# A change to a kernel

A Trainium2 kernel in Tile. Each change is traced through the code before it is run; then its result is given, and at the end why.

## The inputs

From the reference program:

~~~python
D_MODEL = 1024
BATCH = 1
SEQ = 1024
DEPTH = 1
DEC_BATCH = 8
DEC_SEQ = 8
PAST_LEN = 8192
PAGE_SIZE = 128
PLE_DIM = 256
NORM_EPS = 1e-6
GLA_HEADS = 4
GLA_DK = 64
GLA_DV = 128
GLA_KEY = GLA_HEADS * GLA_DK
GLA_VAL = GLA_HEADS * GLA_DV
GLA_GATE_RANK = 16
GLA_GATE_TEMP = 16.0
GLA_CHUNK = 16
GDN_HEADS = 4
GDN_DK = 128
GDN_DV = 128
GDN_KEY = GDN_HEADS * GDN_DK
GDN_VAL = GDN_HEADS * GDN_DV
GDN_CHUNK = 64
CONV_WIDTH = 4
CONV_CH = 2 * GDN_KEY + GDN_VAL
IN_SPLITS = (GLA_KEY, GLA_KEY, GLA_VAL, GLA_GATE_RANK, GLA_VAL,
             CONV_CH, GDN_HEADS, GDN_HEADS, GDN_VAL,
             D_MODEL, D_MODEL)
IN_COLS = sum(IN_SPLITS)
kernel_name = "hybrid_gla_gated_deltanet_decode_step"
_drawn_inputs = setup_inputs
def setup_inputs(seed: int = 0) -> dict:
    key = jax.random.key(seed)
    ks = jax.random.split(key, 24)
    f32 = jnp.float32
    nrm = lambda k, shape, scale: jax.random.normal(k, shape, f32) * scale
    dt = jnp.exp(jax.random.uniform(ks[12], (DEPTH, GDN_HEADS), f32,
                                    minval=float(np.log(1e-3)), maxval=float(np.log(1e-1))))
    return {
        "x_prompt": nrm(ks[0], (BATCH, SEQ, D_MODEL), 1.0),
        "x_sample": nrm(ks[1], (DEC_BATCH, DEC_SEQ, D_MODEL), 1.0),
        "state_gla": nrm(ks[2], (DEPTH, DEC_BATCH, GLA_HEADS, GLA_DK, GLA_DV), 0.5),
        "state_gdn": nrm(ks[3], (DEPTH, DEC_BATCH, GDN_HEADS, GDN_DK, GDN_DV), 0.5),
        "state_conv": nrm(ks[4], (DEPTH, DEC_BATCH, CONV_WIDTH - 1, CONV_CH), 1.0),
        "p_prompt": nrm(ks[5], (DEPTH, BATCH, SEQ, PLE_DIM), 1.0),
        "p_sample": nrm(ks[6], (DEPTH, DEC_BATCH, DEC_SEQ, PLE_DIM), 1.0),
        "norm_w": 1.0 + nrm(ks[7], (DEPTH, D_MODEL), 0.02),
        "w_in": nrm(ks[8], (DEPTH, D_MODEL, IN_COLS), D_MODEL ** -0.5),
        "w_gla_gate": nrm(ks[9], (DEPTH, GLA_GATE_RANK, GLA_KEY), GLA_GATE_RANK ** -0.5),
        "b_gla_gate": nrm(ks[10], (DEPTH, GLA_KEY), 0.1),
        "gla_norm_w": 1.0 + nrm(ks[11], (DEPTH, GLA_DV), 0.02),
        "conv_w": nrm(ks[13], (DEPTH, CONV_WIDTH, CONV_CH), CONV_WIDTH ** -0.5),
        "gdn_a_log": jnp.log(jax.random.uniform(ks[14], (DEPTH, GDN_HEADS), f32, minval=1.0, maxval=16.0)),
        "gdn_dt_bias": dt + jnp.log(-jnp.expm1(-dt)),
        "gdn_norm_w": 1.0 + nrm(ks[15], (DEPTH, GDN_DV), 0.02),
        "w_up_gla": nrm(ks[16], (DEPTH, GLA_VAL, D_MODEL), GLA_VAL ** -0.5),
        "w_up_gdn": nrm(ks[17], (DEPTH, GDN_VAL, D_MODEL), GDN_VAL ** -0.5),
        "w_out": nrm(ks[18], (DEPTH, D_MODEL, D_MODEL), D_MODEL ** -0.5),
        "w_ple_gate": nrm(ks[19], (DEPTH, D_MODEL, D_MODEL), D_MODEL ** -0.5),
        "w_ple": nrm(ks[20], (DEPTH, PLE_DIM, D_MODEL), PLE_DIM ** -0.5),
        "final_norm_w": 1.0 + nrm(ks[21], (D_MODEL,), 0.02),
    }
def setup_inputs(seed=0):
    import zlib
    import numpy as np
    out = dict(_drawn_inputs(seed))
    spreads = {}
    factors = {}
    for name, (base, spread) in spreads.items():
        noise = np.random.default_rng([zlib.crc32(name.encode()), seed]).standard_normal(out[name].shape)
        drawn = base * np.exp(spread * noise) if base else spread * noise
        out[name] = __import__('jax').numpy.asarray(drawn.astype(out[name].dtype))
    for name, factor in factors.items():
        out[name] = (out[name] * factor).astype(out[name].dtype)
    return out
~~~

## The kernel

This version passes the check below. Parts that the changes do not touch are left out, as marked.

~~~python
from contextlib import ExitStack
import numpy as np
import concourse.bass as bass
import concourse.tile as tile
from concourse import mybir
from concourse._compat import with_exitstack
F32 = mybir.dt.float32
F32R = mybir.dt.float32r
U8 = mybir.dt.uint8
AF = mybir.ActivationFunctionType
ALU = mybir.AluOpType
PSUM = bass.MemoryType.PSUM
DRAM = bass.MemoryType.DRAM
P = 128
NP = 1024
NS = 64
T = NP + NS
CH = [(0, 384), (384, 384), (768, 320)]
EPS = 1e-6
NBLK = 34
Y1, Y2 = 1, 1
NWARM = 4
UW, HW = 1116, 544
ORDER = "g0 g1 q0 k0 g2 q1 k1 v0 g3 a0 a1 q2 k2 v1 a2 a3 q3 k3 v2 g4 g5 v3 b0 b1 b2 b3"
C_ID, C_TRI, C_TRB, C_SEG, C_NEG, C_NGS, C_MKS, C_SCN, C_SEL = 0, 128, 256, 384, 512, 640, 704, 768, 832
C_N = 840
V_NW, V_BG, V_GLA, V_GDN, V_FW, V_CW = 0, 8, 10, 11, 12, 20
V_N = 68
B_Q, B_K, B_GDN, B_ZA, B_ZB, B_GA, B_GB = 0, 2, 4, 16, 20, 24, 32
# ... lines 30 to 46 left out
class _Side:
    def __init__(self, units, banks):
        self.free_units, self.free_banks = units, banks
        self.tasks, self.blocked = [], False
    def spawn(self, gen):
        self.tasks.append([gen, 0])
    def tick(self):
        moved = False
        self.blocked = False
        for t in list(self.tasks):
            if t[1] > 0:
                t[1] -= 1
# ... lines 59 to 65 left out
            except StopIteration:
                self.tasks.remove(t)
                moved = True
        return moved
    def until(self, cond):
        while not cond():
            assert self.tick(), "the side tasks wait for each other"
    def units(self, n):
        while self.free_units < n or self.blocked:
            self.blocked = True
            yield -1
        self.free_units -= n
    def banks(self, n):
        while self.free_banks < n:
            yield -1
        self.free_banks -= n
@with_exitstack
def tile_hybrid_step(ctx: ExitStack, tc: tile.TileContext, xT, pT, wmain, wv0, wv1, wup, wout, wpg, wpl, wgate,
# ... lines 84 to 86 left out
    NU, NB = 18, 5
    cp = ctx.enter_context(tc.tile_pool(name="cp", bufs=1))
    xp = ctx.enter_context(tc.tile_pool(name="xp", bufs=1))
    wp = ctx.enter_context(tc.tile_pool(name="wp", bufs=2))
    up = ctx.enter_context(tc.tile_pool(name="up", bufs=NU))
    mp = ctx.enter_context(tc.tile_pool(name="mp", bufs=8 - NB, space=PSUM))
    rp = ctx.enter_context(tc.tile_pool(name="rp", bufs=NB, space=PSUM))
    dp = ctx.enter_context(tc.tile_pool(name="dp", bufs=1, space=DRAM))
    rec = ExitStack()
    kp = rec.enter_context(tc.tile_pool(name="kp", bufs=1))
    sd = _Side(NU, NB)
    def unit(name, dt=F32):
        return up.tile([P, UW], dt, tag="u", name=name)
    def half(name):
        return kp.tile([P, HW], F32, tag="half", name=name, bufs=4)
    def small(name):
        return kp.tile([P, P], F32, tag="sm", name=name, bufs=8)
    def col(name, w=NS):
        return kp.tile([P, NS], F32, tag="col", name=name, bufs=12)[:, 0:w]
    def tiny(name, w=9):
        return kp.tile([P, 18], F32, tag="tiny", name=name, bufs=32)[:, 0:w]
    def wide(name):
        return up.tile([P, 384], F32, tag="wide", name=name, bufs=4)
    def xtile(name, c, dt=F32R):
        return xp.tile([P, 8, CH[c][1]], dt, tag=("xa", "xa", "xb")[c], name=name, bufs=(4, 4, 2)[c])
    def rps(name):
        return rp.tile([P, 512], F32, tag="rp", name=name)
    def mps(name):
        return mp.tile([P, 512], F32, tag="mp", name=name)
    def ufree(n=1):
        sd.free_units += n
    def bfree(n=1):
        sd.free_banks += n
    mm = nc.tensor.matmul
    V, A, G, PE = nc.vector, nc.scalar, nc.gpsimd, nc.tensor
    load = nc.sync.dma_start
    wlist, wready, wraw = [], [], []
    def w_load(raw=False):
        if wlist:
            src, n, w, hw = wlist.pop(0)
            wr = unit("wrv") if raw else wp.tile([P, 1088], F32, tag="wr", name="wr")
            wr = wr[:, :n * w].rearrange("p (k n) -> p k n", n=w)
            load(wr, src)
            wraw.append((wr, n, w, hw))
    def w_split(eng=None, more=True):
        if wraw:
            wr, n, w, hw = wraw.pop(0)
            wh, wl = hw(n, w)
            A.copy(wh, wr)
            (eng or G).tensor_tensor(wl, wr, wh.bitcast(F32), op=ALU.subtract)
            wready.append((wh, wl))
            if more:
                w_load()
    def w_next():
        if not wready:
            w_split()
        r = wready.pop(0)
        return r
    def hw_main(n, w):
        return tuple(wp.tile([P, 1024], F32R, tag=t, name=t)[:, :n * w].rearrange("p (k n) -> p k n", n=w)
                     for t in ("wh", "wl"))
    def hw_unit(n, w):
        return tuple(unit(t, F32R)[:, :n * w].rearrange("p (k n) -> p k n", n=w) for t in ("wvh", "wvl"))
    def after(ins, before):
        tc.add_manual_dep(ins, before.name, mybir.DependencyInfo(mybir.DependencyClass.NoSync, mybir.DependencyReason.DATA),
                          reason="order on the engine")
    ones = cp.tile([P, P], F32, tag="ones", name="ones")
    V.memset(ones, 1.0)
    eps_t = cp.tile([P, 4], F32, tag="eps", name="eps_t")
    V.memset(eps_t[:, 0:1], EPS)
    V.memset(eps_t[:, 1:2], 1.0)
    eps_c, one_c = eps_t[:, 0:1], eps_t[:, 1:2]
    pc = cp.tile([P, V_N], F32, tag="pc", name="pc")
    acts = nc.scalar.preload_act_table_set("natural_log_exp_and_others").ins
    xr = []
    def x_load(c):
        o, w = CH[c]
        gs = []
        for k0, n in (((0, 6), (6, 2)), ((0, 2), (2, 2), (4, 2), (6, 2)), ((0, 3), (3, 3), (6, 2)))[c]:
            if c == 0:
                t = xtile(f"xr{c}{k0}", 2, F32).rearrange("p k w -> p (k w)")
            else:
                t = unit(f"xr{c}{k0}")
            tv = t[:, :n * w].rearrange("p (k w) -> p k w", k=n)
            for i in range(0, n, 2):
                m = min(2, n - i)
                load(tv[:, i:i + m], xT[k0 + i:k0 + i + m, :, o:o + w].rearrange("k p w -> p k w"))
            gs += [tv[:, k] for k in range(n)]
        xr.append(gs)
    xh, xl, xs = [], [], []
    def x_stat(c):
        o, w = CH[c]
        ps = rps(f"ssx{c}")
        ac = None
        for k in range(8):
            sq = wide(f"sqx{c}{k}")
            if c < 2 and k % 2:
                G.tensor_tensor(sq[:, :w], xr[c][k], xr[c][k], op=ALU.mult)
            else:
                A.activation(sq[:, :w], xr[c][k], AF.Square)
            if ac is None:
                ac = sq
            else:
                V.tensor_tensor(ac[:, :w], ac[:, :w], sq[:, :w], op=ALU.add)
        mm(ps[:, :w], ones, ac[:, :w], start=True, stop=True)
        rs = wide(f"rsx{c}")[:, :w]
        A.activation(rs, ps[:, :w], AF.Ln, bias=eps_c, scale=1.0 / 1024)
        A.activation(rs, rs, AF.Exp, scale=-0.5)
        xs.append(rs)
        return ac
    def x_raw(c):
        h_, l_ = xtile(f"xh{c}", c), xtile(f"xl{c}", c)
        xh.append(h_)
        xl.append(l_)
        for k in range(8):
            nw = pc[:, V_NW + k:V_NW + k + 1]
            A.mul(h_[:, k], xr[c][k], nw)
            V.scalar_tensor_tensor(l_[:, k], xr[c][k], nw, h_[:, k].bitcast(F32), op0=ALU.mult, op1=ALU.subtract)
    def x_norm(c):
        if c == len(xh):
            xh.append(xtile(f"xh{c}", c))
            xl.append(xtile(f"xl{c}", c))
        h_, l_ = xh[c], xl[c]
        for k in range(8):
            xn = xr[c][k]
            V.scalar_tensor_tensor(xn, xn, pc[:, V_NW + k:V_NW + k + 1], xs[c], op0=ALU.mult, op1=ALU.mult)
            A.copy(h_[:, k], xn)
            (G if k % 2 else V).tensor_tensor(l_[:, k], xn, h_[:, k].bitcast(F32), op=ALU.subtract)
    def prod(ps, w, ws, base, hi, lo, n, size=6, lo_last=False):
        wh, wl = ws
        seq, late = [], []
        for k in range(n):
            seq += [(wh[:, base + k], hi(k)), (wh[:, base + k], lo(k))]
            (late if lo_last else seq).append((wl[:, base + k], hi(k)))
        seq += late
        for i, (l_, r_) in enumerate(seq):
            mm(ps[:, :w], l_, r_, start=i == 0, stop=i == len(seq) - 1)
            if i % size == size - 1 and i < len(seq) - 1:
                sd.tick()
    def xprod(ps, c, ws, hh, ll, lo_last=False):
        prod(ps, CH[c][1], ws, 0, lambda k: hh[c][:, k], lambda k: ll[c][:, k], 8, lo_last=lo_last)
    def in_block(evac, name, chunks=(0, 1, 2), ws=None, lo_last=False):
        if ws is None:
            ws = w_next()
            w_split()
        for c in chunks:
            o, w = CH[c]
            ps = mps(f"in{name}_{c}")
            xprod(ps, c, ws, xh, xl, lo_last)
            evac(c, ps, o, w)
            sd.tick()
        return ws
    wm = lambda b: (wmain[b], 8, P, hw_main)
    wlist += [wm(B_Q), wm(B_K)] + [(wv0[i], 4, 272, hw_unit) for i in range(2)]
    wlist += [(wv1[i], 4, 264, hw_unit) for i in range(2)] + [wm(B_Q + 1), wm(B_K + 1)]
    items = ORDER.split()
    base = {"q": B_GDN, "k": B_GDN + 1, "v": B_GDN + 2, "a": B_ZA, "b": B_ZB, "g": B_GA}
    wlist += [wm(base[i[0]] + (3 if i[0] in "qkv" else 1) * int(i[1])) for i in items]
    sd.free_units -= 9
    load(pc, pcols)
    w_load()
    x_load(0)
    w_load()
    wz = wide("wz")
    V.memset(wz, 0.0)
    ps = mps("wz")
    for i in range(NWARM):
        mm(ps[:, :384], ones, wz, start=True, stop=True)
    w_load(True)
    w_load(True)
    with tc.issue_after(acts):
        w_split(more=False)
        x_raw(0)
    x_load(1)
    w_split(more=False)
    ac0 = x_stat(0)
    x_load(2)
    K = kp.tile([P, C_N], F32, tag="K", name="K")
    ident = K[:, C_ID:C_ID + P]
    tri = K[:, C_TRI:C_TRI + P]
    load(K, cst)
    rw = kp.tile([P, 8], F32, tag="rw", name="rw")
    load(rw, rows.broadcast_to([P, 8]))
    wg = kp.tile([P, 256], F32, tag="wg", name="wg")
    G.memset(wg, 0.0)
    load(wg[0:16, :], wgate)
    mk = kp.tile([P, P], U8, tag="mk", name="mk")
    mks = kp.tile([P, NS], U8, tag="mks", name="mks")
    neg = K[:, C_NEG:C_NEG + P]
    negs = K[0:NS, C_NGS:C_NGS + NS]
    sel = K[:, C_SEL:C_SEL + 8]
    cw = kp.tile([P, 48], F32, tag="cw", name="cw")
    nwh = kp.tile([P, 2], F32, tag="nwh", name="nwh")
    nea = kp.tile([P, 4], F32, tag="nea", name="nea")
    cvp = kp.tile([P, 12, 3], F32, tag="cvp", name="cvp")
    cvs = kp.tile([P, 12, 24], F32, tag="cvs", name="cvs")
    mh = cp.tile([P, 9], F32, tag="mh", name="mh")
    qa, ka = [None] * 2, [None] * 2
    vr = [[None] * 2 for _ in range(2)]
    vrs = kp.tile([P, 2, P], F32, tag="vrs", name="vrs")
    ab = kp.tile([P, 9, 8], F32, tag="ab", name="ab")
    bs = [None] * 2
    gas = [None] * 3
    done = set()
    def q_ev(hp, rs=None):
        if rs is not None:
            return lambda c, ps, o, w: V.scalar_tensor_tensor(qa[hp][:, o:o + w], ps[:, :w], 0.125, rs,
                                                              op0=ALU.mult, op1=ALU.mult)
        return lambda c, ps, o, w: A.mul(qa[hp][:, o:o + w], ps[:, :w], 0.125)
    def k_ev(hp, rs=None):
        if rs is not None:
            return lambda c, ps, o, w: V.tensor_tensor(ka[hp][:, o:o + w], ps[:, :w], rs, op=ALU.mult)
        return lambda c, ps, o, w: A.copy(ka[hp][:, o:o + w], ps[:, :w])
    def v_tiles(hf, whs, tts, dup, rs=None):
        n = (272, 264)[hf]
        for tt in tts:
            c = tt // 3
            s = slice(P * (tt % 3), P * (tt % 3) + P)
            ps = mps(f"v{tt}_{hf}")
            for k in range(8):
                a_, b_ = whs[k // 4]
                a_, b_ = a_[:, k % 4, :], b_[:, k % 4, :]
                h_, l_ = (xh[c][:, k, s], xl[c][:, k, s]) if tt < 8 else (dup[0][:, k], dup[1][:, k])
                mm(ps[:, :n], h_, a_, start=k == 0, stop=False)
                mm(ps[:, :n], l_, a_, start=False, stop=False)
                mm(ps[:, :n], h_, b_, start=False, stop=k == 7)
                if k in (2, 5):
                    sd.tick()
            if rs is not None:
                A.mul(vr[hf][tt // 4][:, (tt % 4) * 256:(tt % 4) * 256 + 256], ps[:, :256], rs[:, tt:tt + 1])
                A.mul(gas[tt // 4][:, (tt % 4) * P:(tt % 4) * P + 16], ps[:, 256:272], rs[:, tt:tt + 1])
                sd.tick()
                continue
            if tt < 8:
                A.copy(vr[hf][tt // 4][:, (tt % 4) * 256:(tt % 4) * 256 + 256], ps[:, :256])
            else:
                A.copy(vrs[0:NS, hf], ps[0:NS, 0:P])
                A.copy(vrs[NS:P, hf], ps[NS:P, P:256])
            if hf == 0:
                V.tensor_copy(gas[tt // 4][:, (tt % 4) * P:(tt % 4) * P + 16], ps[:, 256:272])
            else:
                V.tensor_copy(ab[:, tt], ps[:, 256:264])
            sd.tick()
    def dup_x():
        dup = []
        for n_, t_ in (("h", xh[2]), ("l", xl[2])):
            d_ = unit(f"dup{n_}", F32R)[:, :NP].rearrange("p (k a n) -> p k a n", k=8, a=2)
            for a in range(2):
                A.copy(d_[:, :, a], t_[:, :, 256:320].bitcast(F32))
            dup.append(d_.rearrange("p k a n -> p k (a n)"))
        return dup
    def vrow(c, h):
        return vr[h // 2][c // 4][:, (c % 4) * 256 + (h % 2) * P:(c % 4) * 256 + (h % 2) * P + P]
    def gates():
        yield from sd.units(3)
        gat = unit("gat")
        for i in range(3):
            yield from sd.banks(1)
            n = 4 if i < 2 else 1
            ps = rps(f"gat{i}")
            for j in range(n):
                PE.transpose(ps[:, j * P:(j + 1) * P], gas[i][:, j * P:(j + 1) * P], ident)
            wd = n * P if i < 2 else NS
            V.tensor_copy(gat[:, i * 512:i * 512 + wd], ps[:, :wd])
            bfree()
            yield 1
        bs[0], bs[1] = unit("b0"), unit("b1")
        for hp in range(2):
            bg = pc[:, V_BG + hp:V_BG + hp + 1]
            for c, (o, w) in enumerate(CH):
                yield from sd.banks(1)
                ps = rps(f"gg{hp}{c}")
                mm(ps[:, :w], wg[:, hp * P:(hp + 1) * P], gat[:, o:o + w], start=True, stop=True)
                e = wide(f"ge{hp}{c}")
                A.activation(e[:, :w], ps[:, :w], AF.Abs, bias=bg)
                A.activation(e[:, :w], e[:, :w], AF.Exp, scale=-1.0)
                A.activation(e[:, :w], e[:, :w], AF.Ln, bias=one_c)
                m = wide(f"gm{hp}{c}")
                V.tensor_scalar(m[:, :w], ps[:, :w], bg, 0.0, op0=ALU.add, op1=ALU.min)
                bfree()
                yield 1
                V.tensor_tensor(bs[hp][:, o:o + w], m[:, :w], e[:, :w], op=ALU.subtract)
# ... lines 369 to 376 left out
    def sc(name):
        return kp.tile([P, 9, 4], F32, tag=name, name=name)
    gd, dcum, ed, ned, kdl, beta, cdec = (sc(n) for n in ("gd", "dcum", "ed", "ned", "kdl", "beta", "cdec"))
    sdec = kp.tile([P, 4, 8], F32, tag="sdec", name="sdec")
    def gdn_scalars():
        A.activation(nea, rw[:, 0:4], AF.Exp)
        V.tensor_scalar(nea, nea, -1.0, None, op0=ALU.mult)
        a3 = ab[:, :, 0:4]
# ... lines 385 to 387 left out
        A.activation(t1, t0, AF.Abs)
        A.activation(t1, t1, AF.Exp, scale=-1.0)
        A.activation(beta, ab[:, :, 4:8], AF.Exp, scale=-1.0)
        yield 1
        V.tensor_scalar(t2, t1, 2.0, None, op0=ALU.add)
        V.reciprocal(t2, t2)
        V.tensor_tensor(t1, t1, t2, op=ALU.mult)
        V.tensor_tensor(t2, t1, t1, op=ALU.mult)
# ... lines 396 to 399 left out
        V.scalar_tensor_tensor(t3, t3, 1.0, t1, op0=ALU.add, op1=ALU.mult)
        V.tensor_scalar(t0, t0, 0.0, None, op0=ALU.max)
        V.scalar_tensor_tensor(t3, t3, 2.0, t0, op0=ALU.mult, op1=ALU.add)
        V.tensor_tensor(gd, v3, nea.unsqueeze(1).broadcast_to([P, 9, 4]), op=ALU.mult)
        V.tensor_scalar(beta, beta, 1.0, None, op0=ALU.add)
# ... lines 405 to 408 left out
        yield 1
        yield from sd.banks(1)
        ps = rps("gds")
        mm(ps[:, 0:32], tri, gd[:, 0:8], start=True, stop=True)
        mm(ps[:, 32:36], K[:, C_TRB:C_TRB + P], gd[:, 8], start=True, stop=True)
        mm(ps[:, 64:96], ones, gd[:, 0:8], start=True, stop=True)
        mm(ps[:, 96:100], K[:, C_SEG:C_SEG + P], gd[:, 8], start=True, stop=True)
        mm(ps[:, 128:160], ones[0:NS], gsel[0:NS], start=True, stop=True)
        V.tensor_copy(dcum, ps[:, 0:36].rearrange("p (t h) -> p t h", h=4))
        A.activation(ed, dcum, AF.Exp)
        V.tensor_tensor(kdl, ps[:, 64:100].rearrange("p (t h) -> p t h", h=4), dcum, op=ALU.subtract)
        A.activation(cdec, ps[:, 64:100].rearrange("p (t h) -> p t h", h=4), AF.Exp)
        A.activation(sdec, ps[:, 128:160].rearrange("p (h b) -> p h b", b=8), AF.Exp)
        bfree()
        A.activation(kdl, kdl, AF.Exp)
        V.tensor_scalar(ned, ed, -1.0, None, op0=ALU.mult)
        yield 1
        yield from sd.banks(1)
        ps = rps("dT")
        PE.transpose(ps[0:36, 0:P], dcum.rearrange("p t h -> p (t h)"), ident)
        drow = small("drow")
        A.copy(drow[0:36], ps[0:36, 0:P])
        bfree()
        load(scr_d, drow[0:36])
        done.add("sc")
    oa, ob = [None] * 4, [None] * 4
    I16 = 1.0 / 16
    def rows_out(ps, tag, n, dst, wcol):
        ssq, rst, orow = tiny(f"ssq{tag}", 4), tiny(f"rst{tag}", 4), half(f"orow{tag}")
        for j in range(n):
            A.activation(orow[:, j * P:(j + 1) * P], ps[:, j * P:(j + 1) * P], AF.Square, accum_out=ssq[:, j:j + 1])
        V.tensor_scalar(ssq, ssq, 1.0 / 128, EPS, op0=ALU.mult, op1=ALU.add) if n == 4 else \
            V.tensor_scalar(ssq[:, :n], ssq[:, :n], 1.0 / 128, EPS, op0=ALU.mult, op1=ALU.add)
# ... lines 442 to 449 left out
        for s, d in dst(ps):
            A.mul(d, s, wcol)
        bfree()
    def gla(hp):
        resv["a"] = 3
        while f"b{hp}" not in done:
            yield 0
        q_, k_, b = qa[hp], ka[hp], bs[hp]
        bS = b[:, NP:T].rearrange("p (j n) -> p j n", n=8)
        qS, kS, keS = (col(f"{n}{hp}") for n in ("qS", "kS", "keS"))
        A.activation(qS, b[:, NP:T], AF.Exp, scale=I16)
        A.activation(kS, b[:, NP:T], AF.Exp, scale=-I16)
        V.tensor_tensor(keS.rearrange("p (j n) -> p j n", n=8), bS[:, :, 7:8].broadcast_to([P, 8, 8]), bS, op=ALU.subtract)
        A.activation(keS, keS, AF.Exp, scale=I16)
        dec = tiny(f"dec{hp}", 16)
        A.activation(dec[:, 0:8], b[:, :NP].rearrange("p (j n) -> p j n", n=P)[:, :, P - 1], AF.Exp, scale=I16)
        A.activation(dec[:, 8:16], bS[:, :, 7], AF.Exp, scale=I16)
        G.tensor_tensor(qS, qS, q_[:, NP:T], op=ALU.mult)
        G.tensor_tensor(kS, kS, k_[:, NP:T], op=ALU.mult)
# ... lines 469 to 473 left out
        for hf in range(2):
            t0 = 512 * hf
            def blk(t, n, o=t0):
                return t[:, o:o + 512].rearrange("p (j n) -> p j n", n=n)
# ... lines 478 to 520 left out
            QK, RS = unit(f"QK{hp}{hf}"), unit(f"RS{hp}{hf}")
# ... lines 522 to 587 left out
        ps = rps(f"attS{hp}")
# ... lines 589 to 620 left out
    gscr = {int(i[1]): dp.tile([P, T], F32, tag=f"gs{i}", name=f"gscr{i}") for i in items if i[0] == "g"}
    scr_a = [dp.tile([NBLK, 1024], F32, tag=f"scra{h}", name=f"scra{h}") for h in range(4)]
    scr_b = [dp.tile([NBLK, 1024], F32, tag=f"scrb{h}", name=f"scrb{h}") for h in range(4)]
    scr_d = dp.tile([36, P], F32, tag="scrd", name="scrd")
    scr_dv = scr_d.rearrange("(c h) t -> h c t", h=4)
    cb, sss, sks, resv = {}, {}, {}, {}
    def conv_in(kind, h):
# ... lines 628 to 631 left out
        R = unit(f"R{kind}{h}")
        S = R[:, 1027:1115].rearrange("p (b i) -> p b i", i=11)
        G.memset(R[:, 0:3], 0.0)
        load(S[:, :, 0:3], sconv[:, ci].rearrange("p (b i) -> p b i", i=3))
        def ev(c, ps, o, w):
            if c < 2:
                A.copy(R[:, 3 + o:3 + o + w], ps[:, :w])
            else:
                A.copy(R[:, 771:1027], ps[:, 0:256])
                A.copy(S[:, :, 3:11], ps[:, 256:320].rearrange("p (b i) -> p b i", i=8))
        in_block(ev, f"g{kind}{h}")
        sd.spawn(conv_rest(kind, h, R, S))
    def conv_rest(kind, h, R, S):
        ci = kind * 4 + h
        n = 1112
        D = unit(f"D{kind}{h}")
# ... lines 648 to 698 left out
        ps = rps(f"ssS{h}{i}")
# ... lines 700 to 708 left out
    def gdn(h):
# ... lines 710 to 735 left out
        G.tensor_tensor(rk, t, mh, op=ALU.pow)
        V.tensor_scalar(eq, ss[:, 9:18], 128 * EPS, 128 * EPS * EPS, op0=ALU.mult, op1=ALU.add)
        yield Y1
        V.tensor_tensor(sk, t, rk, op=ALU.mult)
# ... lines 740 to 747 left out
        for g in range(5):
            yield from sd.banks(1)
            ps = rps(f"kq{h}{g}")
            for c in range(2 * g, min(2 * g + 2, 9)):
# ... lines 752 to 759 left out
                V.scalar_tensor_tensor(Gm[0:m, s], ps[0:m, o + P:o + P + m], rk[0:m, c:c + 1], Gm[0:m, s],
                                       op0=ALU.mult, op1=ALU.mult)
            bfree()
            yield 0
        ATv = AT[:, :NP].rearrange("p (c t) -> p c t", t=P)
# ... lines 765 to 772 left out
        B = unit(f"B{h}")[0:NBLK, :1024]
# ... lines 774 to 777 left out
        for j in range(1, 31):
            n = 31 - j
            tm = kp.tile([NBLK, 256], F32, tag="tm", name="tm", bufs=1)
# ... lines 781 to 794 left out
        X, Z = (half(f"{n}{h}")[:, :512].rearrange("p (c n) -> p c n", n=64) for n in "XZ")
# ... lines 796 to 800 left out
        yield 2
        yield from sd.banks(1)
        ps = rps(f"z32{h}")
        zv = ps.rearrange("p (c n) -> p c n", n=64)
        for c in range(8):
# ... lines 806 to 808 left out
        for i in (32, 96):
            A.copy(Z[i:i + 32, :, 0:32], zv[i:i + 32, :, 0:32])
        bfree()
        yield 1
        yield from sd.banks(1)
        ps = rps(f"x32{h}")
        zv = ps.rearrange("p (c n) -> p c n", n=64)
        for c in range(8):
# ... lines 817 to 822 left out
        V.tensor_copy(X[32:64, :, 0:32], zv[32:64, :, 32:64])
        bfree()
        yield 1
        yield from sd.banks(1)
        ps = rps(f"z64{h}")
        zv = ps.rearrange("p (c n) -> p c n", n=64)
        for c in range(8):
            mm(zv[64:128, c], ATv[0:64, c, 64:128], X[0:64, c], start=True, stop=True)
        A.copy(Z[64:128], zv[64:128])
        bfree()
        yield 1
        yield from sd.banks(1)
        ps = rps(f"x64{h}")
        zv = ps.rearrange("p (c n) -> p c n", n=64)
        for c in range(8):
            mm(zv[0:64, c], Z[64:128, c], ATv[64:128, c, 64:128], start=True, stop=True)
        A.copy(ATv[0:64, :, 64:128], zv[0:64])
        bfree()
        while (2, h) not in cb:
            yield 0
        vt, v_s = cb[2, h]
        vtS, ktS = small(f"vtS{h}"), small(f"ktS{h}")
        yield from sd.banks(1)
        ps = rps(f"trS{h}")
        for i, srs, dst, s_ in ((0, v_s, vtS, sk), (1, k_s, ktS, kes)):
            PE.transpose(ps[0:NS, i * P:(i + 1) * P], srs, ident)
            V.tensor_scalar(dst[0:NS], ps[0:NS, i * P:(i + 1) * P], s_[0:NS, 8:9], None, op0=ALU.mult)
        bfree()
        sso = tiny(f"sso{h}")
        V.memset(sso, 1.0)
        os_ = small(f"os{h}")
        sd.spawn(gdn_sample(h, q_s, k_s, vtS, ktS, AT, Gm, brk, sso, os_))
        S = None
        for c in range(8):
            s = slice(c * P, (c + 1) * P)
            yield from sd.banks(1)
            ps = rps(f"ch{h}{c}")
            if c > 0:
                mm(ps[:, 0:P], k[:, s], S, start=True, stop=True)
# ... lines 862 to 872 left out
            Sn = kp.tile([P, P], F32, tag="S", name=f"S{h}{c}", bufs=3)
# ... lines 874 to 879 left out
            S = Sn
            A.activation(ps[:, 256:384], vt[:, s], AF.Square, accum_out=sso[:, c:c + 1])
            bfree()
            yield 0
        load(gdn_p[h], S)
        while f"smp{h}" not in done:
            yield 0
        ufree(5)
        V.scalar_tensor_tensor(sso, sso, 1.0 / 128, eq, op0=ALU.mult, op1=ALU.add)
        rst = tiny(f"rsto{h}")
        G.tensor_tensor(rst, sso, mh, op=ALU.pow)
        yield 2
        yield from sd.units(1)
        ob[h] = unit(f"ob{h}")
        for g in range(2):
            vg = vt[:, g * 512:(g + 1) * 512].rearrange("p (c v) -> p c v", v=P)
            V.tensor_tensor(vg, vg, rst[:, 4 * g:4 * g + 4].unsqueeze(2).broadcast_to([P, 4, P]), op=ALU.mult)
            yield 1
            yield from sd.banks(1)
            ps = rps(f"obT{h}{g}")
            for j in range(4):
                PE.transpose(ps[:, j * P:(j + 1) * P], vt[:, (4 * g + j) * P:(4 * g + j + 1) * P], ident)
            A.mul(ob[h][:, g * 512:(g + 1) * 512], ps, nwh[:, 1:2])
            bfree()
        hi = slice(NS, P)
        V.tensor_scalar(os_[hi], os_[hi], rst[hi, 8:9], None, op0=ALU.mult)
        yield 0
        yield from sd.banks(1)
        ps = rps(f"obS{h}")
        PE.transpose(ps[:, 0:NS], os_[hi], K[hi, C_ID + NS:C_ID + P])
        A.mul(ob[h][:, NP:T], ps[:, 0:NS], nwh[:, 1:2])
        bfree()
        ufree()
        done.add(f"ob{h}")
    def gdn_sample(h, q_s, k_s, vtS, ktS, AT, Gm, brk, sso, os_):
        S0 = [half(f"S0b{h}{g}")[:, :512] for g in range(2)]
        lo, hi = slice(0, NS), slice(NS, P)
        yield from sd.banks(1)
        ps = rps(f"sa{h}")
        for g in range(2):
            S0v = S0[g].rearrange("p (b v) -> p b v", v=P)
            load(S0v, sgdn[h, :, 4 * g:4 * g + 4])
            kq = half(f"kqm{h}{g}")
            G.memset(kq, 0.0)
            for i, src in ((0, k_s), (1, q_s)):
                V.tensor_copy(kq.rearrange("p (b x) -> p b x", x=136)[:, :, 64 * i + 32 * g:64 * i + 32 * g + 8],
                              src[:, 32 * g:32 * g + 32].rearrange("p (b i) -> p b i", i=8))
            yield 2
            for b_ in range(4):
                mm(ps[:, 0:P], kq[:, b_ * P:(b_ + 1) * P], S0v[:, b_], start=g == 0 and b_ == 0, stop=g == 1 and b_ == 3)
        V.scalar_tensor_tensor(vtS[lo], ps[lo, 0:P], ned[lo, 8, h:h + 1], vtS[lo], op0=ALU.mult, op1=ALU.add)
        qs = small(f"qsS{h}")
        A.mul(qs[hi], ps[hi, 0:P], ed[hi, 8, h:h + 1])
        yield 0
        mm(ps[lo, 256:384], AT[lo, NP:T], vtS[lo], start=True, stop=True)
        vn = small(f"vnS{h}")
        A.mul(vn[lo], ps[lo, 256:384], brk[lo, 8:9])
        yield 0
        mm(ps[hi, 384:512], Gm[lo, NP:T], vn[lo], start=True, stop=True)
        V.tensor_tensor(os_[hi], qs[hi], ps[hi, 384:512], op=ALU.add)
        A.activation(ps[hi, 256:384], os_[hi], AF.Square, accum_out=sso[hi, 8:9])
        bfree()
        for g in range(2):
            vb = half(f"vbb{h}{g}")[lo, :512]
            S0v = S0[g].rearrange("p (b v) -> p b v", v=P)
            G.tensor_tensor(vb.rearrange("p (b v) -> p b v", v=P), vn[lo].unsqueeze(1).broadcast_to([NS, 4, P]),
                            sel[lo, 4 * g:4 * g + 4].unsqueeze(2).broadcast_to([NS, 4, P]), op=ALU.mult)
            G.tensor_tensor(S0v, S0v, sdec[:, h, 4 * g:4 * g + 4].unsqueeze(2).broadcast_to([P, 4, P]), op=ALU.mult)
            yield 2
            yield from sd.banks(1)
            ps = rps(f"dSb{h}{g}")
            mm(ps, ktS[lo], vb, start=True, stop=True)
            V.tensor_tensor(S0[g], S0[g], ps, op=ALU.add)
            bfree()
            load(gdn_s[h, :, 4 * g:4 * g + 4], S0v)
        done.add(f"smp{h}")
    def take(n):
        sd.until(lambda: sd.free_units >= n)
        sd.free_units -= n
    take(2)
    qa[0], ka[0] = unit("qa0"), unit("ka0")
    wq, wk = w_next(), w_next()
    for i in range(3):
        gas[i] = half(f"ga{i}")
        G.memset(gas[i], 0.0)
    take(6)
    w_split(V)
    w_split()
    ufree(2)
    in_block(q_ev(0, xs[0]), "qa0", (0,), wq, True)
    ps = rps("ssr")
    for i in range(3):
        mm(ps[:, i:i + 1], ac0[:, i * P:(i + 1) * P], ones[:, 0:1], start=True, stop=True)
    rsr = tiny("rsr", 3)
    A.activation(rsr, ps[:, 0:3], AF.Ln, bias=eps_c, scale=1.0 / 1024)
    A.activation(rsr, rsr, AF.Exp, scale=-0.5)
    in_block(k_ev(0, xs[0]), "ka0", (0,), wk, True)
    vr[0] = [unit("vr00"), unit("vr01")]
    wv_h = [w_next(), w_next()]
    x_stat(1)
    v_tiles(0, wv_h, (0, 1, 2), None, rsr)
    x_norm(1)
    V.tensor_copy(mk, tri)
    V.tensor_copy(mks, K[:, C_MKS:C_MKS + NS])
    V.tensor_scalar(cw, pc[:, V_CW:V_CW + 48], 0.5, None, op0=ALU.mult)
    V.tensor_scalar(nwh, pc[:, V_GLA:V_GLA + 2], 0.5, None, op0=ALU.mult)
    V.memset(mh, -0.5)
    x_norm(0)
    in_block(q_ev(0), "qa0", (1,), wq)
    in_block(k_ev(0), "ka0", (1,), wk)
    ufree(4)
    x_stat(2)
    x_norm(2)
    v_tiles(0, wv_h, (3, 4, 5), None)
    in_block(q_ev(0), "qa0", (2,), wq)
    in_block(k_ev(0), "ka0", (2,), wk)
    ufree(3)
    w_split()
    w_split()
    take(2)
    dup = dup_x()
    v_tiles(0, wv_h, (6, 7, 8), dup)
    ufree(4)
    sd.spawn(gates())
    sd.spawn(gla(0))
    take(6)
    vr[1] = [unit("vr10"), unit("vr11")]
    wv_h = [w_next(), w_next()]
    w_split()
    w_split()
    v_tiles(1, wv_h, range(9), dup)
    ufree(6)
    sd.spawn(gdn_scalars())
    take(2)
    qa[1], ka[1] = unit("qa1"), unit("ka1")
    in_block(q_ev(1), "qa1")
    in_block(k_ev(1), "ka1")
    sd.spawn(gla(1))
    def z_block(name, o_):
        def ev(c, ps, o, w):
            t = wide(f"zt{name}{c}")
            A.activation(t[:, :w], ps[:, :w], AF.Tanh, scale=0.5)
            V.scalar_tensor_tensor(t[:, :w], t[:, :w], 1.0, ps[:, :w], op0=ALU.add, op1=ALU.mult)
            G.tensor_tensor(o_[:, o:o + w], o_[:, o:o + w], t[:, :w], op=ALU.mult)
        in_block(ev, name)
    def split_pairs(src, name, engs):
        hi, lo = [], []
        for i, s in enumerate(src):
            a, b = unit(f"{name}h{i}", F32R), unit(f"{name}l{i}", F32R)
            hi.append(a)
            lo.append(b)
        def chunk(c):
            o, w = CH[c]
            for i, (s, a, b) in enumerate(zip(src, hi, lo)):
                A.copy(a[:, o:o + w], s[:, o:o + w])
                engs[i % len(engs)].tensor_tensor(b[:, o:o + w], s[:, o:o + w], a[:, o:o + w].bitcast(F32), op=ALU.subtract)
        return hi, lo, chunk
    def gate_spill(m):
        def ev(c, ps, o, w):
            t = wide(f"gs{m}{c}")
            A.activation(t[:, :w], ps[:, :w], AF.Tanh, scale=0.5)
            load(gscr[m][:, o:o + w], t[:, :w])
        in_block(ev, f"gs{m}")
    def run_item(it):
        kind, n = it[0], int(it[1])
        if kind == "a":
            sd.until(lambda: f"gla{n // 2}" in done)
            z_block(f"za{n}", oa[n])
        elif kind == "b":
            sd.until(lambda: f"ob{n}" in done)
            z_block(f"zb{n}", ob[n])
        elif kind == "g":
            gate_spill(n)
        else:
            conv_in("qkv".index(kind), n)
            if kind == "k":
                sd.spawn(gdn(n))
    for it in items:
        run_item(it)
    sd.until(lambda: not sd.tasks)
    load(conv_p, cvp)
    load(conv_s, cvs)
    rec.close()
    lp = ctx.enter_context(tc.tile_pool(name="lp", bufs=1))
    def hw_up(n, w):
        return tuple(lp.tile([P, 512], F32R, tag=t, name=t, bufs=2).rearrange("p (k n) -> p k n", n=w)
                     for t in ("uh", "ul"))
    for br in range(2):
        for m in range(8):
            wlist += [wm((B_GA, B_GB)[br] + m)] if br or m not in gscr else []
            wlist += [(wup[8 * br + m], 4, P, hw_up)]
    wlist += [(wout[m], 8, P, hw_main) for m in range(8)]
    wlist += [(wpl[g], 8, P, lambda n, w: tuple(unit(t, F32R)[:, :n * w].rearrange("p (k n) -> p k n", n=w)
                                                for t in ("wplh", "wpll"))) for g in range(2)]
    wlist += [(wpg[m], 8, P, hw_main) for m in range(8)] * 2
    w_load()
    w_load()
    M = [None] * 8
    def branch(br, og, first, after=None):
        for m in range(8):
            spilled = not br and m in gscr
            while len(wready) < 2 - spilled:
                w_split()
            ws = None if spilled else w_next()
            us = w_next()
            if first:
                M[m] = unit(f"M{m}") if m < 6 else lp.tile([P, UW], F32, tag="M", name=f"M{m}", bufs=2)
            for c, (o, w) in enumerate(CH):
                if spilled:
                    t = lp.tile([P, 384], F32, tag="gt", name=f"gt{br}{m}{c}", bufs=3)
                    load(t[:, :w], gscr[m][:, o:o + w])
                else:
                    pg = mps(f"pg{br}{m}{c}")
                    xprod(pg, c, ws, xh, xl)
                    t = wide(f"gt{br}{m}{c}")
                    A.activation(t[:, :w], pg[:, :w], AF.Tanh, scale=0.5)
                if c == 0 or c == 1 and not spilled:
                    w_split()
                py = mps(f"py{br}{m}{c}")
                prod(py, w, us, 0, lambda k: og[0][k][:, o:o + w], lambda k: og[1][k][:, o:o + w], 4)
                d = M[m][:, o:o + w]
                if first:
# ... lines 1102 to 1107 left out
    def x_splitter(src, name):
        hh, ll = [], []
        def chunk(c):
            o, w = CH[c]
            a, b = xtile(f"{name}h{c}", c), xtile(f"{name}l{c}", c)
            hh.append(a)
            ll.append(b)
            for m in range(8):
                s = src[m][:, o:o + w]
                A.copy(a[:, m], s)
                (V, G, V)[m % 3].tensor_tensor(b[:, m], s, a[:, m].bitcast(F32), op=ALU.subtract)
        return hh, ll, chunk
# ... lines 1120 to 1128 left out
    H = [None] * 8
    Hh, Hl, chunk = x_splitter(H, "H")
    xres = []
    for m in range(8):
        xres.append(unit(f"xres{m}"))
        load(xres[m][:, :T], xT[m])
        if m > 1:
            xres[m - 2] = None
        ws = w_next()
        w_split()
        H[m] = unit(f"H{m}")
        for c, (o, w) in enumerate(CH):
            ps = mps(f"ho{m}{c}")
            xprod(ps, c, ws, Mh, Ml)
# ... lines 1143 to 1145 left out
        if m == 3:
            pr = []
            for k in range(2):
                t = unit(f"pr{k}")
                load(t[:, :T], pT[k])
                pr.append(t)
            ph, pl, pchunk = split_pairs(pr, "p", (G, V))
        if 3 < m < 7:
            pchunk(m - 4)
    wps = [w_next() for _ in range(2)]
    last = None
    for cs in ((0, 1), (2,)):
        acc = {c: lp.tile([P, 384], F32, tag="acc", name=f"acc{c}", bufs=3) for c in cs}
        for m in range(8):
            ws = w_next()
            w_split()
            fw = pc[:, V_FW + m:V_FW + m + 1]
            for c in cs:
                o, w = CH[c]
                hi, lo = (lambda k: ph[k][:, o:o + w]), (lambda k: pl[k][:, o:o + w])
                d = H[m][:, o:o + w]
                t, s = wide(f"et{m}{c}")[:, :w], wide(f"es{m}{c}")[:, :w]
                pg, pp = mps(f"eg{m}{c}"), mps(f"ep{m}{c}")
                if m < 7:
                    xprod(pg, c, ws, Hh, Hl)
                    prod(pp, w, wps[m // 4], 2 * (m % 4), hi, lo, 2)
                    th = A.activation(t, pg[:, :w], AF.Tanh, scale=0.5).ins
                    if last is not None:
                        after(th, last)
                        last = None
                    V.scalar_tensor_tensor(t, t, 1.0, pp[:, :w], op0=ALU.add, op1=ALU.mult)
                    V.scalar_tensor_tensor(d, t, 0.5, d, op0=ALU.mult, op1=ALU.add)
                    if m == 0:
                        A.activation(acc[c][:, :w], d, AF.Square)
                    else:
                        A.activation(s, d, AF.Square)
                        V.tensor_tensor(acc[c][:, :w], acc[c][:, :w], s, op=ALU.add)
                    A.mul(d, d, fw)
# ... lines 1184 to 1186 left out
                hs = [slice(i * n, i * n + n) for i in range(2)]
                ss = [rps(f"ssy{c}{i}") for i in range(2)]
                for i, r in enumerate(hs):
                    mm(ss[i][:, :n], ones, acc[c][:, r], start=True, stop=False)
                A.mul(s, pp[:, :w], 0.5)
                xprod(pg, c, ws, Hh, Hl)
                for i, r in enumerate(hs):
                    th = A.activation(t[:, r], pg[:, r], AF.Tanh, scale=0.5).ins
                    V.scalar_tensor_tensor(t[:, r], t[:, r], 1.0, s[:, r], op0=ALU.add, op1=ALU.mult)
                    V.tensor_tensor(d[:, r], d[:, r], t[:, r], op=ALU.add)
                    V.tensor_tensor(s[:, r], d[:, r], d[:, r], op=ALU.mult)
                    mm(ss[i][:, :n], ones, s[:, r], start=False, stop=True)
                acts = nc.scalar.preload_act_table_set("natural_log_exp_and_others").ins
                after(acts, th)
                if last is not None:
                    after(acts, last)
                rs = wide(f"rsy{c}")
                for i, r in enumerate(hs):
                    after(A.activation(rs[:, r], ss[i][:, :n], AF.Ln, bias=eps_c, scale=1.0 / 1024).ins, acts)
# ... lines 1206 to 1221 left out
    q_a, k_a, v_a, g_a, z_a, qkv, a_b, b_b, z_b, ga, gb = (w[:, cut[n]:cut[n + 1]] for n in range(11))
    def blocks(m):
        k, n = m.shape
        return m.reshape(k // P, P, n // P, P).transpose(2, 1, 0, 3)
    gdn = blocks(qkv).reshape(3, 4, P, 8, P).transpose(1, 0, 2, 3, 4).reshape(12, P, 8, P)
    wmain = np.concatenate([blocks(q_a), blocks(k_a), gdn, blocks(z_a), blocks(z_b), blocks(ga), blocks(gb)], 0)
    def vcols(m):
        return m.reshape(2, 4, P, -1).transpose(0, 2, 1, 3)
# ... lines 1230 to 1245 left out
_OUTS = [("yT", (8, P, T)), ("gla_p", (2, P, P)), ("gdn_p", (4, P, P)), ("conv_p", (P, 12, 3)),
         ("gla_s", (2, P, 8, P)), ("gdn_s", (4, P, 8, P)), ("conv_s", (P, 12, 24))]
def _results(g):
    y = g["yT"].reshape(1024, T).T
    return (
        np.ascontiguousarray(y[:NP]).reshape(1, NP, 1024),
        np.ascontiguousarray(y[NP:]).reshape(8, 8, 1024),
        g["gla_p"].reshape(1, 1, 4, 64, P),
        g["gdn_p"].reshape(1, 1, 4, P, P),
        np.ascontiguousarray(g["conv_p"].transpose(2, 1, 0)).reshape(1, 1, 3, 1536),
        np.ascontiguousarray(g["gla_s"].transpose(2, 0, 1, 3)).reshape(1, 8, 4, 64, P),
        np.ascontiguousarray(g["gdn_s"].transpose(2, 0, 1, 3)).reshape(1, 8, 4, P, P),
        np.ascontiguousarray(g["conv_s"].reshape(P, 12, 8, 3).transpose(2, 3, 1, 0)).reshape(1, 8, 3, 1536),
    )
def kernel(**inputs):
# ... lines 1261 to 1264 left out
    for name, a in _layout(inputs).items():
        a = np.ascontiguousarray(a)
        arrays[f"in_{name}"] = a
        args.append(nc.dram_tensor(f"in_{name}", a.shape, mybir.dt.from_np(a.dtype), kind="ExternalInput").ap())
    for name, shape in _OUTS:
        args.append(nc.dram_tensor(f"out_{name}", shape, F32, kind="ExternalOutput").ap())
# ... lines 1271 to 1275 left out
~~~

## The check

Each version is built for the chip and then run in the instruction-level simulator with its race detector on. The run must end, and the outputs must be finite and agree with the reference within bounds. A version can fail by a data race, a semaphore race, a deadlock, NaN or inf, wrong values, a read of memory that it has not written, or a refusal by the build. The simulator fills memory that was never written with NaN and refuses most reads of bytes that still belong to an earlier tile. Tile gives a tile its slot at its first write; tiles of one tag take their slots in the order in which the code first writes them, while other ready work may be reordered; a deadlock over slots is found when the kernel is built.

## Change 1, to the kernel above

~~~diff
--- before.py
+++ after.py
@@ -173,27 +173,38 @@
                 load(tv[:, i:i + m], xT[k0 + i:k0 + i + m, :, o:o + w].rearrange("k p w -> p k w"))
             gs += [tv[:, k] for k in range(n)]
         xr.append(gs)
-    xh, xl, xs = [], [], []
-    def x_stat(c):
-        o, w = CH[c]
+    xh, xl, xs, xac = [], [], {}, {}
+    def x_sq(c, ks, pool=()):
+        w = CH[c][1]
+        for k in ks:
+            sq = wide(f"sqx{c}{k}")[:, :w]
+            if k in pool:
+                G.tensor_tensor(sq, xr[c][k], xr[c][k], op=ALU.mult)
+            else:
+                A.activation(sq, xr[c][k], AF.Square)
+            if c not in xac:
+                xac[c] = sq
+            else:
+                V.tensor_tensor(xac[c], xac[c], sq, op=ALU.add)
+    def x_rs(c, n=0):
+        yield n
+        w = CH[c][1]
+        rs = xs[c]
+        yield from sd.banks(1)
         ps = rps(f"ssx{c}")
-        ac = None
-        for k in range(8):
-            sq = wide(f"sqx{c}{k}")
-            if c < 2 and k % 2:
-                G.tensor_tensor(sq[:, :w], xr[c][k], xr[c][k], op=ALU.mult)
-            else:
-                A.activation(sq[:, :w], xr[c][k], AF.Square)
-            if ac is None:
-                ac = sq
-            else:
-                V.tensor_tensor(ac[:, :w], ac[:, :w], sq[:, :w], op=ALU.add)
-        mm(ps[:, :w], ones, ac[:, :w], start=True, stop=True)
-        rs = wide(f"rsx{c}")[:, :w]
+        mm(ps[:, :w], ones, xac[c], start=True, stop=True)
+        if c == 0:
+            yield from sd.banks(1)
+            pr = rps("ssr")
+            for i in range(3):
+                mm(pr[:, i:i + 1], xac[c][:, i * P:(i + 1) * P], ones[:, 0:1], start=True, stop=True)
         A.activation(rs, ps[:, :w], AF.Ln, bias=eps_c, scale=1.0 / 1024)
         A.activation(rs, rs, AF.Exp, scale=-0.5)
-        xs.append(rs)
-        return ac
+        bfree()
+        if c == 0:
+            A.activation(rsr, pr[:, 0:3], AF.Ln, bias=eps_c, scale=1.0 / 1024)
+            A.activation(rsr, rsr, AF.Exp, scale=-0.5)
+            bfree()
     def x_raw(c):
         h_, l_ = xtile(f"xh{c}", c), xtile(f"xl{c}", c)
         xh.append(h_)
@@ -258,8 +269,9 @@
         w_split(more=False)
         x_raw(0)
     x_load(1)
+    x_sq(0, range(5), (0, 1, 2))
     w_split(more=False)
-    ac0 = x_stat(0)
+    x_sq(0, range(5, 8))
     x_load(2)
     K = kp.tile([P, C_N], F32, tag="K", name="K")
     ident = K[:, C_ID:C_ID + P]
@@ -959,25 +971,29 @@
     take(2)
     qa[0], ka[0] = unit("qa0"), unit("ka0")
     wq, wk = w_next(), w_next()
-    for i in range(3):
-        gas[i] = half(f"ga{i}")
-        G.memset(gas[i], 0.0)
     take(6)
     w_split(V)
     w_split()
     ufree(2)
-    in_block(q_ev(0, xs[0]), "qa0", (0,), wq, True)
-    ps = rps("ssr")
+    wv_h = [w_next(), w_next()]
+    rsr = tiny("rsr", 3)
+    xs[0] = wide("rsx0")
+    evs = []
+    in_block(lambda *a: evs.append(a), "qa0", (0,), wq, True)
+    sd.spawn(x_rs(0, 1))
+    x_sq(1, range(8), (1, 3, 5))
+    in_block(lambda *a: evs.append(a), "ka0", (0,), wk, True)
+    sd.until(lambda: not sd.tasks)
+    q_ev(0, xs[0])(*evs[0])
+    k_ev(0, xs[0])(*evs[1])
     for i in range(3):
-        mm(ps[:, i:i + 1], ac0[:, i * P:(i + 1) * P], ones[:, 0:1], start=True, stop=True)
-    rsr = tiny("rsr", 3)
-    A.activation(rsr, ps[:, 0:3], AF.Ln, bias=eps_c, scale=1.0 / 1024)
-    A.activation(rsr, rsr, AF.Exp, scale=-0.5)
-    in_block(k_ev(0, xs[0]), "ka0", (0,), wk, True)
+        gas[i] = half(f"ga{i}")
+        G.memset(gas[i], 0.0)
     vr[0] = [unit("vr00"), unit("vr01")]
-    wv_h = [w_next(), w_next()]
-    x_stat(1)
+    xs[1] = wide("rsx1")
+    sd.spawn(x_rs(1, 4))
     v_tiles(0, wv_h, (0, 1, 2), None, rsr)
+    sd.until(lambda: not sd.tasks)
     x_norm(1)
     V.tensor_copy(mk, tri)
     V.tensor_copy(mks, K[:, C_MKS:C_MKS + NS])
@@ -988,9 +1004,12 @@
     in_block(q_ev(0), "qa0", (1,), wq)
     in_block(k_ev(0), "ka0", (1,), wk)
     ufree(4)
-    x_stat(2)
+    x_sq(2, range(8))
+    xs[2] = wide("rsx2")[:, :320]
+    sd.spawn(x_rs(2, 4))
+    v_tiles(0, wv_h, (3, 4, 5), None)
+    sd.until(lambda: not sd.tasks)
     x_norm(2)
-    v_tiles(0, wv_h, (3, 4, 5), None)
     in_block(q_ev(0), "qa0", (2,), wq)
     in_block(k_ev(0), "ka0", (2,), wk)
     ufree(3)
~~~

### Trace

1. The hunks, in diff order.
- `x_stat` is replaced by `x_sq` (squares and running sum, tag "wide") and by the generator `x_rs` (bank tag "rp", outputs `xs[c]`, and `rsr` for c = 0). `xs` and `xac` become dicts.
- The prologue now runs `x_sq(0, range(5), (0, 1, 2))` before the second `w_split(more=False)` and `x_sq(0, range(5, 8))` after it.
- The main start moves the `gas` memsets (tag "half") later and `wv_h` earlier. It defers both chunk-0 evictions (tag "mp") through `evs`, spawns `x_rs(0, 1)` and `x_rs(1, 4)`, and puts `x_sq(1, ...)` between the two blocks.
- The chunk-2 part runs `x_sq(2, ...)`, spawns `x_rs(2, 4)`, and moves `v_tiles(0, wv_h, (3, 4, 5), None)` ahead of `x_norm(2)`.

2. Sums of squares. For c = 0, k = 0 the test `if c not in xac` stores `sqx00[:, :384]`. k = 1 to 4 add to it, and the second call with k = 5, 6, 7 finds c in `xac` and continues, so eight terms enter once each. c = 1 and c = 2 each take `range(8)` in one call. Addition order is unchanged. For c = 2 every view is 320 wide, and `xs[2] = wide("rsx2")[:, :320]` matches. `xs[0]` and `xs[1]` are full 384-wide tiles and CH gives 384 for both. The GpSimd operands are SBUF float32, so no PSUM operand reaches it.

3. Does a square read data that is already normalised in place? `x_norm(c)` writes `xn` back into `xr[c][k]`. Code order is `x_sq(0)` in the prologue, `x_sq(1)` before `x_norm(1)`, `x_norm(0)` after that, and `x_sq(2)` before `x_norm(2)`. All squares read raw values.

4. Slots of tag "wide", four of them. First-write order is sqx00..07 (after wz), sqx10..17, rsx0, rsx1, sqx20..27, rsx2. While sqx1k is written, sqx00 is held for the matmul in `x_rs(0)` and sqx10 for the one in `x_rs(1)`, leaving two slots for sqx11 to sqx17. Each of these is released by one vector add. Could rsx0 wait on something behind it? At its first write the holders are sqx00, sqx10 and at most two rotating squares whose adds need nothing later. rsx0 therefore gets a slot. At rsx1 the holders are sqx10 and rsx0, which makes three. By sqx20 both `x_norm(1)` and `x_norm(0)` precede, so rsx0 and rsx1 drain. sqx20, a rotating square and rsx2 fit. No slot cycle forms.

5. Run of `x_rs(0, 1)`. The spawn comes after the qa0 block. The ka0 block has 24 matmuls with ticks at i = 5, 11, 17 and one after the eviction call, so four ticks. The first resume meets `yield n` with n = 1, a later tick counts it down, and the body then runs. The middle of `tick` is left out, but `sd.until(lambda: not sd.tasks)` follows in any case. Both `sd.banks(1)` calls find 5 free, giving 3, and two `bfree()` restore 5. Neither yields.

6. Does `x_rs(0)` see names already bound? `rs = xs[c]` runs after the first yield, and `xs[0] = wide("rsx0")` and `rsr = tiny("rsr", 3)` stand above the spawn. `rsr` is a variable of the enclosing function, bound before the generator body runs. For c = 1, `xs[1]` is bound before its spawn, and `xs[2]` likewise. The name `pr` inside the generator is local.

7. The matmuls emitted inside the ka0 accumulation group. ssx0 and ssr lie in the rp pool, the ka0 group in the mp pool, so they occupy different banks. The Trainium skill's PSUM page says `first_mm` clears bits only in the bank being written. The three one-column matmuls into ssr each start a group in the same bank. Each clears the others' bits but not their data, and none accumulates afterwards, so columns 0, 1, 2 survive.

8. Deferred evictions. `in_block` calls `evac(c, ps, o, w)`, so evs[0] = (0, qa0 tile, 0, 384) and evs[1] is the ka0 tile. mp has 8 − 5 = 3 banks. wz's last access is the warm-up matmul and nothing else there stays live, so two banks are held and one is free. `q_ev(0, xs[0])(*evs[0])` and the `k_ev` call come after `sd.until`, so the write of rsx0 precedes its read in code and Tile orders it. The first `v_tiles` tile needs the third bank, and later ones reuse those released by the two vector evictions. Those evictions depend only on `x_rs(0)`, whose matmuls are ahead of the v_tiles matmuls. Each instruction has one PSUM tensor input.

9. Can PE, ACT and Pool block one another? PE in the ka0 block reaches ssx0's matmul, which needs the chunk-0 sum produced by instructions in the prologue. ACT has the x_sq(1) squares ahead of Ln. They need the loads of chunk 1 and wide slots, and step 4 shows that those slots come from vector adds and not from PE. Pool squares k = 1, 3, 5 need the same. No instruction waits for one behind it.

10. Weight order. The two early splits give B_Q and B_K, taken as wq and wk. `w_split(V)` and `w_split()` make the two wv0 pairs. `wv_h = [w_next(), w_next()]` moved up pops exactly those, because the intervening `in_block` calls pass `ws` and neither pop nor split. The list order stays the same.

11. Units. The pool has 18. The live set around `v_tiles` is xr1 (4), xr2 (3), wv halves (4), qa/ka (2) and vr (2), which is 15, or 17 while the two wrv tiles remain. qa0 is now first written later but still after wvh/wvl and before ka0 and vr00. The total is within 18.

12. The `gas` memsets. They now follow the evictions but precede `v_tiles(0, wv_h, (0, 1, 2), None, rsr)`, the first writer of the 16-column strips. The columns outside the strips are zero before `gates` transposes them. Three half tiles of four are taken, in the same order among themselves.

13. Chunk 1. Spawned with n = 4, `x_rs(1, 4)` meets three tiles of three ticks each in `v_tiles`, so nine ticks. The `until` then makes sure before `x_norm(1)` reads `xs[1]`. The `rsr` scale in `v_tiles` was written by the finished `x_rs(0)`. `x_norm(1)` finds `len(xh) == 1` and appends, `x_norm(0)` does not append, and `x_norm(2)` finds 2 and appends.

14. The moved `v_tiles(... (3, 4, 5) ...)`. Each has c = tt // 3 = 1, so it reads xh[1] and xl[1], written by `x_norm(1)`. It does not touch chunk 2. xh2 and xl2 use tag "xb", whose two slots held xr0. The last read of xr0 is in `x_norm(0)`, well before. The `qa0`/`ka0` (2,) blocks still follow `x_norm(2)`, and `dup_x` follows too.

15. A leftover user of the removed return value? `ac0` appears only in the removed line, and printed uses of `xs` are `x_norm`, `x_rs` and the two chunk-0 evictions. The bank account returns to 5 before `gates` is spawned.

16. No fault was found in the printed lines. The riskiest new access is the late read of the two held mp tiles together with rsx0. It is closed by `sd.until(lambda: not sd.tasks)` directly above the evictions and by three mp banks against two held. The tightest resource is the "wide" tag, with at most three long-lived tiles in four slots. The forecast is that the version passes, with the unseen part of `tick` as the small remaining doubt.

Verdict before the run: it passes the check (chance of passing: 92 in 100).

### Result

The version passed the check.

## Why change 1 passed

A near version read memory that it had not written, or went out of bounds:

~~~text
RuntimeError: Attempt to read data for sbuf tensor rsx0_227 (id: 67) accessed memory that's potentially conflicting with
  - sqx15_268 (line 109, id: 73)
~~~

From that version to this one:

~~~diff
--- before.py
+++ after.py
@@ -979,8 +979,12 @@
     rsr = tiny("rsr", 3)
     xs[0] = wide("rsx0")
-    in_block(q_ev(0, xs[0]), "qa0", (0,), wq, True)
+    evs = []
+    in_block(lambda *a: evs.append(a), "qa0", (0,), wq, True)
     sd.spawn(x_rs(0, 1))
     x_sq(1, range(8), (1, 3, 5))
-    in_block(k_ev(0, xs[0]), "ka0", (0,), wk, True)
+    in_block(lambda *a: evs.append(a), "ka0", (0,), wk, True)
+    sd.until(lambda: not sd.tasks)
+    q_ev(0, xs[0])(*evs[0])
+    k_ev(0, xs[0])(*evs[1])
     for i in range(3):
         gas[i] = half(f"ga{i}")
~~~

The weak point is the order in which `rsx0` is written and read. `xs[0] = wide("rsx0")` gives it no slot. The checker's statement says that a tile gets its slot at its first write, and that write is `A.activation(rs, ps[:, :w], AF.Ln, ...)` in `x_rs(0)`, which runs only when the side tasks tick.

In the near version `in_block(q_ev(0, xs[0]), "qa0", (0,), wq, True)` issued the eviction's read of `rsx0` before `sd.spawn(x_rs(0, 1))` had even queued the generator, so the code held a read with no earlier write. The message fits: the read of `rsx0_227` met bytes potentially conflicting with `sqx15_268`, another tile of tag "wide". That the reader was this qa0 eviction is likely, since the message names the tensor but not the instruction.

This version stores the arguments with `lambda *a: evs.append(a)`, drains the tasks with `sd.until(lambda: not sd.tasks)`, and only then runs `q_ev(0, xs[0])(*evs[0])` and the `k_ev` call. Both reads now follow both activations on `rs`. The price is two accumulators held in tag "mp", which has `8 - NB` = 3 banks, so one is left and the held pair needs only work already issued.

The rule comes from the checker's statement; the order comes from the code.

The trace in hindsight. Step 8 decided it: it puts the write of `rsx0` ahead of its reads through `sd.until`, and step 16 names that as the riskiest access. Four wordings are false.
- Step 5, "Both `sd.banks(1)` calls find 5 free": the first finds 5 and the second finds 4, which leaves 3.
- Step 8, "Those evictions depend only on `x_rs(0)`": each also reads its own qa0 or ka0 accumulator.
- Step 12, "the first writer of the 16-column strips": `G.memset(gas[i], 0.0)` covers the whole tile and writes them first.
- Step 15, "only in the removed line": `ac0` stands in two removed lines, its assignment and the three-column `mm`.

None changes the outcome. Step 5 rested partly on `tick`, partly left out. The pass settles the doubts about "wide" slots, banks and units for this build, and says nothing about the chip.

To carry over. When a statistic moves into a generator that runs on later ticks, check that each consumer is issued after the generator's first write of the tile, by a drain such as `sd.until` above it, and count the PSUM banks that the delayed evictions hold.
